# A change to a kernel

A Trainium2 kernel in Tile. Each change is traced through the code before it is run; then its result is given, and at the end why.

## The inputs

From the reference program:

~~~python
D_MODEL = 1024
BATCH = 1
SEQ = 512
DEPTH = 1
HEAD_DIM = 64
A_HEADS = 6
A_BRANCHES = ((128, 1), (512, 4), (2048, 16))
B_HEADS = 4
B_KEY_DIM = 32
B_VAL_DIM = 64
B_GATE_RANK = 16
B_GATE_TAU = 16.0
B_CHUNK = 16
C_HEADS = 6
C_BLOCK = 256
C_TOPK = 3
C_QCHUNK = 16
REL_BUCKETS = 32
REL_MAX_DIST = 2048
D_FF = 4 * D_MODEL
EPS = 1e-6
NEG_INF = -1e30
A_WIDTH = A_HEADS * HEAD_DIM
B_QK = B_HEADS * B_KEY_DIM
B_WIDTH = B_HEADS * B_VAL_DIM
C_WIDTH = C_HEADS * HEAD_DIM
MIX_WIDTH = A_WIDTH + B_WIDTH + C_WIDTH
IN_SIZES = (A_WIDTH, A_WIDTH, A_WIDTH, B_QK, B_QK, B_WIDTH, B_WIDTH, B_GATE_RANK, C_WIDTH, C_WIDTH, C_WIDTH)
IN_WIDTH = sum(IN_SIZES)
D_RNN = 1280
RNN_BLOCK = 64
N_RNN_BLOCKS = D_RNN // RNN_BLOCK
CONV_WIDTH = 4
LRU_C = 8.0
N_HEADS_MLA = 16
QK_NOPE = 64
QK_ROPE = 32
V_HEAD = 64
Q_LORA = 384
KV_LORA = 256
ROPE_THETA = 10000.0
Q_BLOCK = 128
D_FF_2 = 2816
FFN_CONV = 3
D_IN = D_RNN + Q_LORA + KV_LORA + QK_ROPE + 2 * D_MODEL
def setup_inputs(seed=0):
    out = dict(first_inputs(seed))
    for name, value in second_inputs(seed + 1).items():
        if name != "x":
            out[name + "_2"] = value
    return out
def setup_inputs(seed=0):
    import zlib
    import numpy as np
    out = dict(_drawn_inputs(seed))
    spreads = {}
    factors = {'norm1_w': 3.622,
     'gla_b_a': 4.137,
     'gla_norm_w': 8.0,
     'norm2_w': 3.366,
     'final_norm_w': 2.829,
     'b_ada_2': 3.409,
     'norm1_g_2': 8.0,
     'conv_b_2': 7.486,
     'b_gate_a_2': 64.0,
     'b_gate_x_2': 64.0,
     'q_norm_g_2': 8.0,
     'w_uq_2': 3.319,
     'kv_norm_g_2': 8.0,
     'norm2_g_2': 8.0,
     'ffn_conv_b_2': 33.593,
     'final_g_2': 7.708}
    for name, (base, spread) in spreads.items():
        noise = np.random.default_rng([zlib.crc32(name.encode()), seed]).standard_normal(out[name].shape)
        drawn = base * np.exp(spread * noise) if base else spread * noise
        out[name] = __import__('jax').numpy.asarray(drawn.astype(out[name].dtype))
    for name, factor in factors.items():
        out[name] = (out[name] * factor).astype(out[name].dtype)
    return out
~~~

## The kernel

This version passes the check below. Parts that the changes do not touch are left out, as marked.

~~~python
import math
from contextlib import ExitStack
import numpy as np
import concourse.bass as bass
import concourse.tile as tile
from concourse import mybir
from concourse._compat import with_exitstack
F32 = mybir.dt.float32
R32 = mybir.dt.float32r
I32 = mybir.dt.int32
AF = mybir.ActivationFunctionType
ALU = mybir.AluOpType
PSUM = bass.MemoryType.PSUM
P = 128
S = 512
NT = S // P
D = 1024
KD = D // P
# ... lines 19 to 24 left out
X0, QL0, KVL0, KR0, GR0, GM0 = 0, 1280, 1664, 1920, 1952, 2976
# ... lines 26 to 38 left out
VCOL = {}
# ... lines 40 to 45 left out
C_ID, C_BLK, C_VM, C_BO, C_SEL, C_CAUS = 0, 128, 256, 264, 392, 516
C_INVF, C_SGN = 1028, 1029
NCST = 1030
def _constants():
# ... lines 50 to 68 left out
    m = ((d >= 0) & (d <= 128)).astype(np.float64) + ((d >= 0) & (d % 4 == 0)) + ((d >= 0) & (d % 16 == 0))
    add = np.zeros((12, 640), np.float32)
    add[:6] = np.where(m > 0, np.log(np.maximum(m, 1)), NEG)
# ... lines 72 to 77 stand in the diff
    def __init__(self):
        self.at = dict(PE=0.0, DVE=0.0, ACT=0.0, POOL=0.0, SP=0.0)
        self.ready, self.last = {}, {}
        self.table = None
        self.banks = []
# ... lines 83 to 85 left out
    def of(self, tile):
        return self.ready.get(tile.tensor.name, 0.0)
# ... lines 88 to 91 left out
            self.last[tile.tensor.name] = (self.bank_free(self.banks[i]), "DVE")
# ... lines 93 to 135 left out
        on = [nm(a) for a in outs]
# ... lines 137 to 162 left out
class Engine:
    def __init__(self, clock, real, key):
        self.clock, self.real, self.key = clock, real, key
    def __getattr__(self, op):
        fn = getattr(self.real, op)
# ... lines 168 to 172 left out
class Side:
    def __init__(self, st, gen):
        self.st, self.gen, self.need, self.over = st, gen, (), False
    def peek(self):
        t = 0.0
        for n in self.need:
            if n == "b":
                t = max(t, self.st.ck.banks_free(2))
            elif callable(n):
                if not n():
                    return INF
            elif isinstance(n, float):
                t = max(t, n)
            else:
                t = max(t, self.st.ck.of(n))
        return t
    def step(self):
        try:
            n = next(self.gen)
            self.need = n if isinstance(n, tuple) else () if n is None else (n,)
# ... lines 193 to 199 stand in the diff
        self.loaded = self.split = 0
    def add(self, job):
        job.c0 = len(self.chunks)
        self.chunks += job.chunks
# ... lines 204 to 206 left out
    def ahead(self, upto):
        upto = min(upto, len(self.chunks))
        while self.split < upto:
# ... lines 210 to 212 left out
            self.chunks[self.split].cut()
            self.split += 1
    def start(self):
# ... lines 216 to 224 stand in the diff
        s.step()
        if s.over:
            self.sides.remove(s)
    def pump(self):
        at = self.ck.at
# ... lines 230 to 249 stand in the diff
            if ok():
                return
            self.idle()
    def drain(self, s):
        self.until(lambda: s.over)
    def flush(self):
        late, self.late = self.late, []
        for fn in late:
            fn()
# ... lines 259 to 270 stand in the diff
            for c, ready, fn in j.atoms():
                self.ahead(j.c0 + c + 1)
                while True:
# ... lines 274 to 278 left out
                    if at["PE"] >= r:
                        self.pump()
                        break
                fn()
# ... lines 283 to 289 stand in the diff
            if j.guard:
                self.guards.append(j.guard)
class Chunk:
    def __init__(self, load, cut):
        self.load, self.cut = load, cut
class Job:
    pre = guard = None
# ... lines 297 to 302 stand in the diff
        _body(ctx, tc, I, out, dbg or {})
def _body(ctx, tc, I, out, dbg):
    nc = tc.nc
    ck = Clock()
    V, A, G, T, SP = (Engine(ck, e, k) for e, k in ((nc.vector, "DVE"), (nc.scalar, "ACT"), (nc.gpsimd, "POOL"),
                                                      (nc.tensor, "PE"), (nc.sync, "SP")))
    cnt = [0]
    def tl(pool, shape, dt=F32, tag=None, **kw):
        cnt[0] += 1
        return pool.tile(list(shape), dt, tag=tag, name=f"{tag}_{cnt[0]}", **kw)
    def f(ap):
        return ap.bitcast(F32)
    cp = ctx.enter_context(tc.tile_pool(name="cp", bufs=1))
    wp = ctx.enter_context(tc.tile_pool(name="wp", bufs=PART_BUFS))
    ap_ = ctx.enter_context(tc.tile_pool(name="actp", bufs=ACT_BUFS))
# ... lines 318 to 327 left out
    def col(name, i=0, n=1):
        return cols[:, VCOL[name] + i:VCOL[name] + i + n]
# ... lines 330 to 336 left out
    st = Stream(ck)
    ALL = slice(0, S)
    HALVES = (slice(0, S // 2), slice(S // 2, S))
    def act_tile():
        return tl(ap_, [P, 2, S], R32, tag="act")
    def bank(w=S):
        b = tl(pp, [P, w], tag="b")
        ck.new_bank(b)
        return b
    def mm3(ps, wh, wl, xh, xl, first, last):
        T.matmul(ps, wh, xh, start=first, stop=False)
        T.matmul(ps, wh, xl, start=False, stop=False)
        T.matmul(ps, wl, xh, start=False, stop=last)
    def chunk(W, k0, nk, segs):
        tot = sum(s[1] for s in segs)
        c = Chunk(None, None)
        def load():
# ... lines 354 to 364 left out
        c.load, c.cut = load, cut
        return c
    def pieces(W, kt0, n, segs):
        tot = sum(s[1] for s in segs)
        parts = -(-n // min(8, 1024 // tot))
        per = -(-n // parts)
        out_ = []
        for k in range(0, n, per):
            nk = min(per, n - k)
            out_ += [(len(range(0, k, per)), j) for j in range(nk)]
        return [chunk(W, kt0 + k, min(per, n - k), segs) for k in range(0, n, per)], out_
    class Feat(Job):
        def __init__(self, W, kt0, n, seglists, acts, evacs, pre=None, guard=None, halves=False,
                     after=None):
            self.pre, self.acts, self.evacs, self.guard, self.after = pre, acts, evacs, guard, after
            self.n = n
# ... lines 381 to 392 stand in the diff
            for h, sl in enumerate(self.spans):
                if h:
                    st.late += self.ends(0)
                acts = self.acts[h] if isinstance(self.acts, tuple) else self.acts
# ... lines 397 to 410 stand in the diff
            banks, sl = self.banks[h], self.spans[h]
            h %= len(self.spans)
            more = [lambda: self.after(h)] if self.after else []
            return [lambda e=e, ps=ps: e(ps, sl) for e, ps in zip(self.evacs, banks)] + more
    class Tok(Job):
        need = NT
        def __init__(self, W, n, segs, acts, evac, pre=None, guard=None):
# ... lines 418 to 422 left out
        def atoms(self):
            w = self.w
            for k in range(self.n):
                ci, j = self.where[k]
# ... lines 427 to 429 left out
                for t in range(NT):
                    def fn(c=c, j=j, k=k, t=t):
# ... lines 432 to 442 left out
    def split(dst, src):
        A.copy(dst[0], src)
        V.tensor_sub(dst[1], src, f(dst[0]))
    def split_scaled(dst, src, s):
        A.activation(dst[0], src, AF.Copy, scale=s)
        V.scalar_tensor_tensor(dst[1], src, s, f(dst[0]), ALU.mult, ALU.subtract)
    def parts(t, r0=0, r1=P):
        return t[r0:r1, 0, :], t[r0:r1, 1, :]
    def dump(name, tiles, two=False):
# ... lines 452 to 459 left out
    w2c = I["w_in_2"][0]
# ... lines 461 to 464 left out
    box = {}
    def col_means(acc, sl=ALL):
        t0, t1 = sl.start // P, sl.stop // P
        ps = bank()
# ... lines 469 to 473 left out
        A.activation(r, src, AF.Sqrt, bias=epst, scale=1.0 / n)
# ... lines 475 to 482 left out
    def spread(pool, dg, tag, bufs=1):
        n = dg.shape[1]
        ps = bank(n * P)
# ... lines 486 to 489 left out
    def add_sq(acc, src, pool, first, scale=1.0, sl=ALL):
# ... lines 491 to 496 left out
    done = {}
    def after_scores(*ids):
        return lambda: all((i, "s") in done for i in ids)
    def after_values(*ids):
# ... lines 501 to 507 stand in the diff
        @staticmethod
        def off(i):
# ... lines 510 to 533 left out
        def turn(self, h, j):
# ... lines 535 to 538 left out
                T.transpose(pb[:, P * (i - j):P * (i - j) + P], h["p"][:, o:o + P], ident)
            tt = tl(self.pool, [P, 2, n], R32, tag=f"pt{j}", bufs=1)
# ... lines 541 to 557 stand in the diff
            before = None
            for h in self.live:
                if h["app"] == NT:
# ... lines 561 to 567 stand in the diff
                n = len(h["norm"])
                if n < len(h["exp"]):
                    yield h["exp"][n], self.norm, (h, n)
                s = len(h["exp"])
                if s < NT:
                    yield max(b2, ck.of(h["q"]()), ck.of(h["k"]())), self.scores, (h, s)
                before = h
            if self.wait and sum(len(h["pt"]) < NT for h in self.live) < 2 and len(self.live) < 3:
                h = self.wait[0]
                if (not self.live or len(self.live[-1]["exp"]) == NT) and h["ready"]():
                    yield max(b2, ck.of(h["q"]()), ck.of(h["k"]())), self.begin, (h,)
        def begin(self, h):
            self.live.append(self.wait.pop(0))
            h.update({"exp": [], "norm": [], "pt": [], "app": 0})
            self.scores(h, 0)
        def peek(self):
            return min([p[0] for p in self.parts()] + [INF])
        def step(self):
            now = ck.at["PE"] + st.SLACK
            can = list(self.parts())
            _, fn, args = next((p for p in can if p[0] <= now), min(can, key=lambda p: p[0]))
# ... lines 589 to 591 left out
    sp = stc.enter_context(tc.tile_pool(name="st", bufs=1))
# ... lines 593 to 600 left out
        c0 = VCOL[names[0]]
# ... lines 602 to 620 left out
        ps = bank()
# ... lines 622 to 624 left out
    for t in range(NT):
        junk = tl(sp, [P, D], tag="junk", bufs=2)
        ss = tl(sp, [P, 1], tag="ss", bufs=4)
        A.activation(junk, xts[t], AF.Square, accum_out=ss)
        A.activation(ss, ss, AF.Sqrt, bias=epst, scale=1.0 / D)
# ... lines 630 to 636 stand in the diff
        vt = gl((P, NT, 256), "vtok", 1)
        al = gl((P, NT, 16), "alr", 1)
        for t in range(NT):
            A.copy(vt[:, t, :], pss[t][:, :256])
# ... lines 641 to 644 left out
        A.activation(t, ps, AF.Copy, scale=float(32 ** -0.5))
# ... lines 646 to 686 left out
    def gla():
# ... lines 688 to 690 left out
        ps = bank()
# ... lines 692 to 696 left out
        ps = bank()
# ... lines 698 to 701 left out
        A.activation(u, u, AF.Exp, scale=-1.0)
        A.activation(u, u, AF.Ln, bias=1.0)
# ... lines 704 to 715 left out
        A.activation(ke, ke, AF.Exp, scale=1.0 / 16)
# ... lines 717 to 721 left out
        A.activation(qe, B, AF.Exp, scale=1.0 / 16)
        yield ke, "b"
        ps = bank()
# ... lines 725 to 752 left out
        q_ = []
# ... lines 754 to 792 left out
        po = [bank().rearrange("p (n h i) -> p n h i", n=8, h=4) for _ in range(2)]
# ... lines 794 to 812 left out
        for t in range(NT):
            r = 64 * (t % 2)
            for h in range(4):
                src = po[t // 2][r:r + 64, :, h, :]
                dst = os_[h // 2][64 * (h % 2):64 * (h % 2) + 64, t * P:(t + 1) * P].rearrange("p (n i) -> p n i", i=16)
# ... lines 818 to 830 left out
        for j in range(2):
# ... lines 832 to 837 left out
            V.tensor_scalar(nw, col("gla_norm_w", j), 0.5, None, ALU.mult)
            V.scalar_tensor_tensor(o_, o_, nw, box["sil", j], ALU.mult, ALU.mult)
            a = act_tile()
# ... lines 841 to 846 stand in the diff
    def head1(key, j):
        kind, pr = divmod(key, 3)
        mb = (0, 5)[kind] + pr
        def load():
            tb = tl(box["at"], [P, S], tag="tb", bufs=3)
            G.dma_start(tb, bias_src(6 * kind + 2 * pr + j))
            return tb
# ... lines 854 to 868 stand in the diff
    def b1(shape=(P, S), tag="u", bufs=2):
        return tl(box["b1"], shape, tag=tag, bufs=bufs)
    def load_xraw(m):
        t = box["xraw", m] = tl(box["xr"], [P, NT, P], tag="xraw", bufs=3)
# ... lines 873 to 890 left out
    def close_mixing():
        dump("mix", mix, True)
        atc.close()
        box["b1"] = b1c.enter_context(tc.tile_pool(name="b1", bufs=1, side="right", reuse_waits="tile"))
# ... lines 895 to 900 left out
        ps = col_means(acc)
# ... lines 902 to 905 left out
        box[key] = spread(box["b1"], dg, "R")
# ... lines 907 to 928 left out
    for g in range(4):
        hid = [None] * 8
        for ms in groups(8, 2 if g == 0 else 1):
            ff_jobs.append(Feat(wf1, 0, KD, [[(P * (8 * g + m), P)] for m in ms], h2, [ev_ff1(hid, m) for m in ms],
                                guard=lambda: "R1" in box))
# ... lines 934 to 943 stand in the diff
        cact = tl(cp, [P, KD], tag="cact")
        A.activation(cact, col("c_2", 0, 8), AF.Tanh, scale=0.5)
        V.scalar_tensor_tensor(cact, cact, 1.0, col("c_2", 0, 8), ALU.add, ALU.mult)
        V.tensor_scalar(cact, cact, 0.5, None, ALU.mult)
        raws = {}
        def fetch(i):
            g, kk = divmod(i, 4)
            raws[i] = b1((P, 2, S), "wada", 3)
            G.dma_start(raws[i], wada[kk * 256:(kk + 1) * 256, g * S:(g + 1) * S].rearrange("(k p) m -> p k m", p=P))
        fetch(0)
        fetch(1)
        old = None
        for i in range(49):
            g, kk = divmod(i, 4)
            if i + 2 < 48:
                fetch(i + 2)
            if i < 48:
                yield raws[i], ck.at["PE"] + 4000.0
            if kk == 0 and old is not None:
                yield old, "b"
                ps = bank()
                for j in range(4):
                    T.matmul(ps[:, j:j + 1], old[:, P * j:P * j + P], ones[:, 0:1], start=True, stop=True)
                V.tensor_add(modc[:, 4 * g - 4:4 * g], ps[:, :4], col("b_ada_2", 4 * g - 4, 4))
            if i == 48:
                break
            if kk == 0:
                macc = b1(tag="macc")
            for j in range(2):
                k = 2 * kk + j
                if k == 0:
                    V.tensor_scalar(macc, raws[i][:, j, :], cact[:, 0:1], None, ALU.mult)
                else:
                    V.scalar_tensor_tensor(macc, raws[i][:, j, :], cact[:, k:k + 1], macc, ALU.mult, ALU.add)
            raws.pop(i)
            old = macc
# ... lines 980 to 998 stand in the diff
        V.tensor_scalar(fg, sc, 1.0, None, ALU.add)
        for g in gains:
            V.tensor_mul(fg, fg, g)
        return fg
    def between(h):
        sl = HALVES[h]
        yield lambda: "mod" in box, box["acc1"], box["acc2"], "b"
        if h == 0:
            box["fg"] = mod_gain(SC1, col("norm1_g_2", 0, 8), col("final_norm_w", 0, 8))
        p1, p2 = col_means(box["acc1"], sl), col_means(box["acc2"], sl)
        r1 = box["r1", h] = rstd(box["b1"], p1, D, "rc")
        r2 = b1((P, NT // 2), "r2", 2)
        V.tensor_mul(r2, r1, r1)
        V.tensor_mul(r2, p2, r2)
        A.activation(r2, r2, AF.Sqrt, bias=epst, scale=1.0 / D)
        V.reciprocal(r2, r2)
        V.tensor_mul(r2, r2, r1)
        dg = spread_diag(box["b1"], r2)
        yield dg, "b"
        Rn = spread(box["b1"], dg, "Rn", 2)
        yield Rn
        yield from shifted_norm(box["b1"], x1, box["fg"], Rn, SH1, h3, h3h, h, sl)
        if all(a is not None for a in h3):
            dump("h3", h3, True)
            st.side(after_between())
    def after_between():
# ... lines 1025 to 1030 left out
        for m in range(KD):
            for h, sl in enumerate(HALVES):
                V.scalar_tensor_tensor(x1[m][:, sl], x1[m][:, sl], col("final_norm_w", m), R1[h], ALU.mult, ALU.mult)
# ... lines 1034 to 1063 stand in the diff
        V.reciprocal(sb, sb)
        V.tensor_mul(sa, sa, sb)
# ... lines 1066 to 1087 stand in the diff
            V.scalar_tensor_tensor(ang, kk, -c, ang, ALU.mult, ALU.add)
        V.tensor_scalar(ang, ang, 3.1415925, -3.1415925, ALU.min, ALU.max)
        hpi = tl(kp, [P, 1], tag="hpi")
# ... lines 1091 to 1093 left out
        A.activation(ang, ang, AF.Abs)
        A.activation(cos, ang, AF.Sin, bias=hpi, scale=-1.0)
        yield sin
        V.tensor_scalar(sin, sin, cst[:, C_SGN:C_SGN + 1], None, ALU.mult)
# ... lines 1098 to 1159 stand in the diff
                yield rs_[n]
                V.scalar_tensor_tensor(ms_[n], rs_[n], 1.0, ms_[n], ALU.add, ALU.mult)
                V.tensor_tensor(ms_[n], ms_[n], zz, ALU.max)
            yield ms_[1]
# ... lines 1164 to 1169 left out
            for n, b in enumerate(bs):
                yield rs_[n]
                y = act_tile()
                split((y[:, 0, :], y[:, 1, :]), rs_[n])
# ... lines 1174 to 1180 stand in the diff
    def ev_gm(m):
        def e(ps, sl):
            t = tl(box["ml"], [P, S], tag="sgo", bufs=2)
            A.activation(t, ps, AF.Tanh, scale=0.5)
            G.dma_start(sg_dram[m], t)
        return e
    def ev_prnn(m):
        def e(ps, sl):
            t = box["gr", m]
            V.scalar_tensor_tensor(t, t, 1.0, ps, ALU.add, ALU.mult)
            G.dma_start(t1_dram[m], t)
        return e
    def ev_lat(key, n, name):
        def e(pss):
# ... lines 1195 to 1203 left out
            if key == 1:
                kr = box["kr"] = tl(box["rn"], [P, NT, 4, 32], tag="kr", bufs=1)
                for t in range(NT):
                    A.copy(kr[:, t], pss[t][:, w:w + 32].unsqueeze(1).to_broadcast([P, 4, 32]))
            box["lat", key] = raw
        return e
# ... lines 1210 to 1228 stand in the diff
    caus = cst[:, C_CAUS:C_CAUS + S]
    ym = [None] * KD
    qn, kvn = [None] * 3, [None] * 2
    def rotate(pool, ps, scale, o):
        xq, sw = tl(pool, [P, S], tag="ro", bufs=2), tl(pool, [P, S], tag="ro", bufs=2)
        A.activation(xq, ps, AF.Copy, scale=scale)
        V.stream_shuffle(sw, xq, list(range(16, 32)) + list(range(16)))
        V.tensor_mul(xq, xq, box["cos"])
        V.tensor_mul(sw, sw, box["sin"])
# ... lines 1238 to 1241 left out
        ps = bank()
# ... lines 1243 to 1249 left out
    def latents():
        for key, dst, name in ((0, qn, "q_norm_g_2"), (1, kvn, "kv_norm_g_2")):
# ... lines 1252 to 1263 left out
        mp = box["ml"] = mlc.enter_context(tc.tile_pool(name="ml", bufs=1, side="right", reuse_waits="tile"))
        box["qz"] = [tl(mp, [P, 2, S], R32, tag=f"qz{j}") for j in range(4)]
        kz = box["kz2"] = [tl(mp, [P, 2, S], R32, tag=f"kz{j}") for j in range(4)]
        krot = box["krot"]
        for j in range(4):
            G.memset(f(box["qz"][j])[UQ[j]:UQ[j] + 32], 0.0)
            G.memset(f(kz[j])[UQ[j]:UQ[j] + 32], 0.0)
            split(parts(kz[j], RQ[j], RQ[j] + 32), krot[RQ[j]:RQ[j] + 32, :])
        box["mla"] = True
        st.side(Attention(mp, [head2(h) for h in range(16)]))
    def ev_rope(g):
        def e(ps, sl):
            qr = box["qr", g] = tl(box["ml"], [P, S], tag="qr", bufs=1)
            rotate(box["ml"], ps, -qs, qr)
        return e
    def ev_qn(g, pr):
        def e(ps, sl):
            qr = box["qr", g]
            for j in range(2):
# ... lines 1283 to 1289 stand in the diff
            for j in range(2):
                split(parts(box["kz2"][2 * pr + j], 64 * j, 64 * j + 64), ps[64 * j:64 * j + 64, :])
            box["kn", g, pr] = True
        return e
    def ev_v2(g):
        def e(pss):
            vs = [tl(ap_, [P, 2, NT, P], R32, tag="act") for _ in range(2)]
            for t in range(NT):
                for pr in range(2):
                    split((vs[pr][:, 0, t, :], vs[pr][:, 1, t, :]), pss[t][:, P * pr:P * pr + P])
            for pr in range(2):
                box["vp", g, pr] = vs[pr]
        return e
# ... lines 1303 to 1320 stand in the diff
        v = Tok(wukv, 2, [(128 * (h0 + j) + 64, 64) for j in range(4)], kvn, ev_v2(g),
                guard=after_values(*range(max(4 * g - 6, 0), 4 * g - 2)) if g else None)
        qk = []
# ... lines 1324 to 1344 left out
    def open_ff():
# ... lines 1346 to 1348 left out
        box["ff"] = ffc.enter_context(tc.tile_pool(name="ff", bufs=1, side="right", reuse_waits="tile"))
# ... lines 1350 to 1379 left out
            add_sq(box["acc"], x3[m], box["ff"], m == 0, sl=sl)
        return e
# ... lines 1382 to 1388 stand in the diff
            box["fg2"] = mod_gain(SC2, col("norm2_g_2", 0, 8))
        sl = HALVES[h]
        yield box["acc"], "b"
        rc = rstd(box["ff"], col_means(box["acc"], sl), D, "rc")
        dg = spread_diag(box["ff"], rc)
        yield dg, "b"
        R = spread(box["ff"], dg, "R", 2)
        yield R
        yield from shifted_norm(box["ff"], x3, box["fg2"], R, SH2, h4, h4h, h, sl)
        if h:
            dump("merged", mg, True)
            dump("x3", x3)
    def ev_up(hid, j, c):
        def conv(ps, ct, sl):
            y = ff("cv", 4)
            A.activation(y, ps, AF.Identity, scale=col("ffn_conv_w_2", 88 + ct), bias=col("ffn_conv_b_2", ct))
            V.scalar_tensor_tensor(y[:, 1:], ps[:, :S - 1], col("ffn_conv_w_2", 44 + ct), y[:, 1:], ALU.mult, ALU.add)
            V.scalar_tensor_tensor(y[:, 2:], ps[:, :S - 2], col("ffn_conv_w_2", ct), y[:, 2:], ALU.mult, ALU.add)
            return y
# ... lines 1408 to 1454 left out
        for ms in groups(8, 2) if not last else ((0, 1), (2,), (3,), (4,), (5,)):
# ... lines 1456 to 1478 left out
        ps = bank()
# ... lines 1480 to 1488 left out
        ps = bank()
# ... lines 1490 to 1497 left out
    box["gl"] = glc.enter_context(tc.tile_pool(name="gl", bufs=1, side="left", reuse_waits="tile"))
    box["at"] = atc.enter_context(tc.tile_pool(name="at", bufs=1, side="right", reuse_waits="tile"))
    box["wa2"] = gl((16, P), "wa2", 1)
    G.dma_start(box["wa2"], I["gla_w_a2"][0])
    box["kz"] = [tl(box["at"], [P, 2, S], R32, tag=f"kz{j}") for j in range(2)]
    for j in range(2):
        G.memset(f(box["kz"][j])[64 * (1 - j):64 * (1 - j) + 64], 0.0)
    dump("h1", h1, True)
    st.side(gla())
    st.side(Attention(box["at"], [head1(key, j) for key in range(6) for j in range(2)]))
    st.run(jobs1 + wo_jobs + ff_jobs)
    st.flush()
    xrc.close()
    st.side(krope())
    st.run(p4_jobs)
    st.flush()
    st.side(latents())
# ... lines 1515 to 1527 left out
def kernel(**inputs):
# ... lines 1529 to 1537 left out
    for name, a in given.items():
        a = _np.ascontiguousarray(a)
        arrays[f"in_{name}_dram"] = a
        args[name] = nc.dram_tensor(f"in_{name}_dram", a.shape, _mybir.dt.from_np(a.dtype), kind="ExternalInput").ap()
    outs = []
    for i, (shape, dtype) in enumerate(_OUTS):
        dt = _mybir.dt.from_np(_np.dtype(dtype))
        outs.append(nc.dram_tensor(f"out_{i}_dram", shape, dt, kind="ExternalOutput").ap())
# ... lines 1546 to 1549 left out
~~~

## The check

Each version is built for the chip and then run in the instruction-level simulator with its race detector on. The run must end, and the outputs must be finite and agree with the reference within bounds. A version can fail by a data race, a semaphore race, a deadlock, NaN or inf, wrong values, a read of memory that it has not written, or a refusal by the build. The simulator fills memory that was never written with NaN and refuses most reads of bytes that still belong to an earlier tile. Tile gives a tile its slot at its first write; tiles of one tag take their slots in the order in which the code first writes them, while other ready work may be reordered; a deadlock over slots is found when the kernel is built.

## Change 1, to the kernel above

~~~diff
--- before.py
+++ after.py
@@ -72,6 +72,7 @@
     add[6:] = np.where(d >= 0, 0.0, NEG)
     return c, onehot, add
 RAW_BUFS, PART_BUFS, ACT_BUFS, BANKS = 3, 4, 20, 8
+LIMIT, SHORT = 6000.0, 1200.0
 INF = float("inf")
 class Clock:
     TABLES = {AF.Exp: "e", AF.Tanh: "e", AF.Ln: "l", AF.Sqrt: "q", AF.Sin: "s"}
@@ -193,7 +194,7 @@
         except StopIteration:
             self.over = True
 class Stream:
-    SLACK, BACKLOG = 100.0, 2500.0
+    SLACK = 100.0
     def __init__(self, ck):
         self.ck = ck
         self.chunks, self.jobs, self.sides, self.late, self.guards = [], [], [], [], []
@@ -216,9 +217,10 @@
         while self.loaded < min(RAW_BUFS, len(self.chunks)):
             self.chunks[self.loaded].load()
             self.loaded += 1
-    def side(self, s):
+    def side(self, s, limit=LIMIT):
         if not hasattr(s, "peek"):
             s = Side(self, s)
+        s.limit = limit
         self.sides.append(s)
         return s
     def step(self, s):
@@ -230,20 +232,21 @@
         again = True
         while again:
             again = False
-            if max(at["DVE"], at["ACT"]) > at["PE"] + self.BACKLOG:
-                return
+            behind = max(at["DVE"], at["ACT"]) - at["PE"]
             for s in self.sides:
-                if s.peek() <= at["PE"] + self.SLACK:
+                if behind <= s.limit and s.peek() <= at["PE"] + self.SLACK:
                     self.step(s)
                     again = True
                     break
     def idle(self, until=INF):
+        if self.late and not self.guards:
+            self.flush()
+            return
         at = self.ck.at
-        t = min([s.peek() for s in self.sides] + [until])
+        busy = max(at["DVE"], at["ACT"])
+        t = min([max(s.peek(), busy - s.limit) for s in self.sides] + [until])
         assert t < INF, "nothing left to run"
         at["PE"] = max(at["PE"], t)
-        if max(at["DVE"], at["ACT"]) > at["PE"] + self.BACKLOG:
-            at["PE"] = min(until, max(at["DVE"], at["ACT"]) - self.BACKLOG)
     def until(self, ok):
         while True:
             self.pump()
@@ -259,12 +262,12 @@
     def run(self, jobs):
         at = self.ck.at
         for j in jobs:
+            for g in self.guards:
+                self.until(g)
+            self.guards = []
             if j.pre:
                 self.flush()
                 j.pre()
-            for g in self.guards:
-                self.until(g)
-            self.guards = []
             self.until(lambda: self.ck.banks_free(j.need) < INF)
             j.begin()
             n = 0
@@ -283,7 +286,7 @@
                 n += 1
                 if n == 1:
                     self.flush()
-                if n % 4 == 2:
+                if n % 4 == 2 and j.whole():
                     self.ahead(min(j.c0 + c + 3, j.c0 + c + 1 + PART_BUFS - j.held) if j.held > 1 else j.c0 + c + 3)
             self.flush()
             self.late += j.ends()
@@ -297,6 +300,8 @@
     held = 1
     need = 1
     chunks = ()
+    def whole(self):
+        return True
 def body(tc, I, out, dbg=None):
     with ExitStack() as ctx:
         ctx.enter_context(tc.manual_schedule())
@@ -381,12 +386,13 @@
             self.sets = []
             self.chunks = []
             self.spans = HALVES if halves else (ALL,)
-            for segs in seglists:
-                cs, where = pieces(W, kt0, n, segs)
-                self.sets.append((len(self.chunks), where))
-                self.chunks += cs
-            self.held = len(self.chunks) if len(seglists) > 1 or halves else 1
+            got = [pieces(W, kt0, n, segs) for segs in seglists]
+            self.chunks = [c for cs in zip(*[g[0] for g in got]) for c in cs]
+            self.sets = [[(len(got) * ci + i, j) for ci, j in where] for i, (_, where) in enumerate(got)]
+            self.held = len(self.chunks) if halves else len(got)
             self.need = len(self.sets) * len(self.spans)
+        def whole(self):
+            return not isinstance(self.acts, tuple) or self.acts[1][-1] is not None
         def begin(self):
             self.banks = [[bank(s.stop - s.start) for _ in self.sets] for s in self.spans]
         def atoms(self):
@@ -397,14 +403,14 @@
                 for k in range(self.n):
                     if acts[k] is None:
                         st.until(lambda: acts[k] is not None)
-                    for (c0, where), ps in zip(self.sets, self.banks[h]):
+                    for where, ps in zip(self.sets, self.banks[h]):
                         ci, j = where[k]
-                        c = self.chunks[c0 + ci]
+                        c = self.chunks[ci]
                         def fn(c=c, j=j, ps=ps, k=k, sl=sl, a=acts[k]):
                             mm3(ps, c.hi[:, j, :], c.lo[:, j, :], a[:, 0, sl], a[:, 1, sl], k == 0, k == self.n - 1)
                         def ready(c=c, a=acts[k]):
                             return max(ck.of(c.hi), ck.of(c.lo), ck.of(a))
-                        yield c0 + ci, ready, fn
+                        yield ci, ready, fn
                         if h and k == 0:
                             st.flush()
         def ends(self, h=-1):
@@ -501,7 +507,7 @@
         return lambda: all((i, "o") in done for i in ids)
     class Attention:
         def __init__(self, pool, heads):
-            self.pool, self.wait, self.live = pool, list(heads), []
+            self.pool, self.wait, self.live, self.po = pool, list(heads), [], None
         @property
         def over(self):
             return not self.wait and not self.live
@@ -541,17 +547,23 @@
             split((tt[:, 0, :], tt[:, 1, :]), pb[:, :n])
             h["pt"].append(tt)
         def apply(self, h, j):
+            r = h["r"]
             if j == 0:
-                h["po"] = bank()
+                if r == 0:
+                    self.po = bank()
+                h["po"] = self.po
             tt = h["pt"][j]
             vh, vl = h["v"](j)
-            mm3(h["po"][:, P * j:], vh, vl, tt[:, 0, :], tt[:, 1, :], j == 0, j == NT - 1)
+            mm3(h["po"][r:r + 64, P * j:], vh[:, r:r + 64], vl[:, r:r + 64], tt[:, 0, :], tt[:, 1, :], j == 0, j == NT - 1)
             h["app"] += 1
+            if j == NT - 1:
+                done[h["id"], "o"] = True
+                if r == 0:
+                    self.live.remove(h)
         def put(self, h):
-            r, dst = h["r"], h["dst"]()
-            split((dst[r:r + 64, 0, :], dst[r:r + 64, 1, :]), h["po"][r:r + 64, :])
-            h["done"]()
-            done[h["id"], "o"] = True
+            dst = act_tile()
+            split((dst[:, 0, :], dst[:, 1, :]), h["po"])
+            h["done"](dst)
             self.live.remove(h)
         def parts(self):
             b2 = ck.banks_free(2)
@@ -561,7 +573,7 @@
                     yield ck.of(h["po"]), self.put, (h,)
                 elif h["app"] < len(h["pt"]):
                     j = h["app"]
-                    yield max(ck.of(h["pt"][j]), b2 if j == 0 else 0.0), self.apply, (h, j)
+                    yield max(ck.of(h["pt"][j]), b2 if j == 0 and h["r"] == 0 else 0.0), self.apply, (h, j)
                 j = len(h["pt"])
                 if len(h["norm"]) == NT and j < NT and (before is None or before["app"] > j):
                     yield max(h["norm"][-1], b2), self.turn, (h, j)
@@ -630,7 +642,7 @@
         V.reciprocal(ss, ss)
         V.tensor_scalar(xt[:, t, :], xts[t], ss, None, ALU.mult)
     mix = [None] * 8
-    glc, atc, xrc = (ExitStack() for _ in range(3))
+    glc, atc, xrc, kpc, rnc, mlc = (ExitStack() for _ in range(6))
     def gl(shape=(P, S), tag="ta", bufs=6):
         return tl(box["gl"], shape, tag=tag, bufs=bufs)
     def ev_btok(pss):
@@ -841,6 +853,7 @@
             split((a[:, 0, :], a[:, 1, :]), o_)
             mix[3 + j] = a
         glc.close()
+        box["kp"] = kpc.enter_context(tc.tile_pool(name="kp", bufs=1, side="left", reuse_waits="tile"))
         box["xr"] = xrc.enter_context(tc.tile_pool(name="xr", bufs=1, side="left", reuse_waits="tile"))
         for m in range(3):
             load_xraw(m)
@@ -854,15 +867,10 @@
         def v(jt):
             a = box["v", kind, pr]
             return a[:, 0, jt, :], a[:, 1, jt, :]
-        def dst():
-            if ("mix", mb) not in box:
-                box["mix", mb] = act_tile()
-            return box["mix", mb]
-        def finished():
-            if j == 1:
-                mix[mb] = box["mix", mb]
+        def finished(a):
+            mix[mb] = a
         return dict(id=(1, key, j), ready=lambda: ("k", key) in box and ("v", kind, pr) in box, q=lambda: box["q", key],
-                    load=load, k=lambda: box["kz"][j], v=v, dst=dst, done=finished, r=64 * j)
+                    load=load, k=lambda: box["kz"][j], v=v, done=finished, r=64 * j)
     b1c = ExitStack()
     x1 = [None] * KD
     h2 = [None] * KD
@@ -934,10 +942,11 @@
         for ms in groups(8, 2):
             ff_jobs.append(Feat(wf2, 8 * g, KD, [[(P * m, P)] for m in ms], hid, [ev_ff2(g, m) for m in ms]))
     ff_jobs[-2:] = [Feat(wf2, 24, KD, [[(P * m, P)] for m in (6, 7)], hid, [ev_ff2(3, m) for m in (6, 7)], halves=True,
-                         after=lambda h: st.side(between(h)))]
+                         after=lambda h: st.side(between(h), SHORT))]
     def start_ff():
         st.side(norm_chain("R1"))
-        st.side(modulation())
+        st.side(rnn_setup(), SHORT)
+        st.side(modulation(), SHORT)
     ff_jobs[0].pre = start_ff
     wada = I["w_ada_2"][0]
     def modulation():
@@ -980,19 +989,26 @@
         box["mod"] = True
     SH1, SC1, GA1, SH2, SC2, GA2 = (modc[:, 8 * j:8 * j + 8] for j in range(6))
     h3, h3h = [None] * KD, ([None] * KD, [None] * KD)
-    kpc, rnc, mlc = ExitStack(), ExitStack(), ExitStack()
     def shifted_norm(pool, x, fg, R, sh, dst, halves, h, sl):
-        for m in range(KD):
-            other = halves[1 - h][m]
-            tile_ = act_tile() if other is None else other
-            t = tl(pool, [P, S // 2], tag="uh", bufs=4)
-            V.scalar_tensor_tensor(t, x[m][:, sl], fg[:, m:m + 1], R, ALU.mult, ALU.mult)
-            a = tile_[:, :, sl]
-            A.activation(a[:, 0, :], t, AF.Identity, bias=sh[:, m:m + 1])
-            V.scalar_tensor_tensor(a[:, 1, :], t, sh[:, m:m + 1], f(a[:, 0, :]), ALU.add, ALU.subtract)
-            halves[h][m] = tile_
-            if other is not None:
-                dst[m] = tile_
+        old = None
+        for m in range(KD + 1):
+            new = None
+            if m < KD:
+                other = halves[1 - h][m]
+                tile_ = act_tile() if other is None else other
+                t = tl(pool, [P, S // 2], tag="uh", bufs=4)
+                V.scalar_tensor_tensor(t, x[m][:, sl], fg[:, m:m + 1], R, ALU.mult, ALU.mult)
+                new = m, t, tile_
+            if old:
+                i, u, tile_ = old
+                a = tile_[:, :, sl]
+                V.scalar_tensor_tensor(a[:, 1, :], u, sh[:, i:i + 1], f(a[:, 0, :]), ALU.add, ALU.subtract)
+                halves[h][i] = tile_
+                if halves[1 - h][i] is not None:
+                    dst[i] = tile_
+            if new:
+                A.activation(new[2][:, 0, sl], t, AF.Identity, bias=sh[:, m:m + 1])
+            old = new
             yield
     def mod_gain(sc, *gains):
         fg = tl(cp, [P, KD], tag="fg", bufs=2)
@@ -1034,30 +1050,26 @@
             G.dma_start(x2_dram[m], x1[m])
             yield
         b1c.close()
-        box["kp"] = kpc.enter_context(tc.tile_pool(name="kp", bufs=1, side="left", reuse_waits="tile"))
         box["rn"] = rnc.enter_context(tc.tile_pool(name="rn", bufs=1, side="right", reuse_waits="tile"))
-        yield from rnn_setup()
+        gw = box["gw"] = [tl(box["rn"], [P, 2, P], tag=f"gw{j}") for j in range(2)]
+        for g in gw:
+            G.memset(g, 0.0)
         box["rnn"] = True
     def rt(tag, bufs=2, w=S):
         return tl(box["rn"], [P, w], tag=tag, bufs=bufs)
     def rnn_setup():
         kp = box["kp"]
-        cos, sin = tl(kp, [P, S], tag="cos"), tl(kp, [P, S], tag="sin")
-        box["cos"], box["sin"] = cos, sin
-        nz, zz = rt("nz", 1), rt("zz", 1)
-        box["nz"], box["zz"] = nz, zz
-        gw = box["gw"] = [tl(box["rn"], [P, 2, P], tag=f"gw{j}") for j in range(3)]
-        for g in gw:
-            G.memset(g, 0.0)
-        posi = tl(box["rn"], [P, S], I32, tag="r", bufs=2)
+        cos, sin, nz, zz = (tl(kp, [P, S], tag=t) for t in ("cos", "sin", "nz", "zz"))
+        box["cos"], box["sin"], box["nz"], box["zz"] = cos, sin, nz, zz
+        posi = b1(tag="macc").bitcast(I32)
         pos = I["positions_2"]
         G.dma_start(posi, bass.AP(tensor=pos.tensor, offset=pos.offset, ap=[[0, P], [1, S]]))
         lru = col("lru_param_2", 0, 10)
-        sa, sb, sc = (tl(box["rn"], [P, 10], tag=f"c8{j}") for j in range(3))
-        c8h, c8n, ba, bx = (tl(box["rn"], [P, 10], tag=f"c9{j}") for j in range(4))
+        sa, sb, sc, c8h, c8n, ba, bx = (tl(kp, [P, 10], tag=f"c8{j}") for j in range(7))
         box["c8"] = c8h, c8n, ba, bx
         A.activation(sa, lru, AF.Abs)
         A.activation(sa, sa, AF.Exp, scale=-1.0)
+        yield sa
         V.tensor_scalar(ba, col("b_gate_a_2", 0, 10), 0.5, None, ALU.mult)
         V.tensor_scalar(bx, col("b_gate_x_2", 0, 10), 0.5, None, ALU.mult)
         V.tensor_scalar(sb, sa, 2.0, None, ALU.add)
@@ -1066,22 +1078,25 @@
         V.tensor_mul(sb, sa, sa)
         V.memset(sc, 1.0 / 19)
         for n in (17, 15, 13, 11, 9, 7, 5, 3, 1):
+            yield ck.at["PE"] + 2000.0
             V.tensor_mul(sc, sc, sb)
             V.tensor_scalar(sc, sc, 1.0 / n, None, ALU.add)
+        yield
         V.tensor_mul(sc, sc, sa)
         V.tensor_scalar(sa, lru, -1.0, 0.0, ALU.mult, ALU.max)
         V.scalar_tensor_tensor(sc, sc, 2.0, sa, ALU.mult, ALU.add)
         V.tensor_scalar(c8h, sc, -4.0, None, ALU.mult)
         V.tensor_scalar(c8n, sc, 4.0, None, ALU.mult)
-        yield posi
-        ang, kk = rt("i"), rt("a")
+        yield posi, ck.at["PE"] + 5000.0
+        ang, kk = b1(tag="macc"), b1(tag="macc")
         V.tensor_copy(ang, posi)
         V.tensor_scalar(zz, ang, 0.0, 1e-30, ALU.is_equal, ALU.max)
         V.tensor_scalar(nz, ang, 0.0, None, ALU.not_equal)
+        yield ck.at["PE"] + 5000.0
         V.tensor_scalar(ang, ang, cst[:, C_INVF:C_INVF + 1], None, ALU.mult)
         V.tensor_scalar(kk, ang, float(1 / (2 * math.pi)), 12582912.0, ALU.mult, ALU.add)
         V.tensor_scalar(kk, kk, 12582912.0, None, ALU.subtract)
-        yield
+        yield ck.at["PE"] + 5000.0
         c1 = 6.28125
         c2 = 2028.0 / 1048576.0
         for c in (c1, c2, 2 * math.pi - c1 - c2):
@@ -1098,62 +1113,67 @@
     yr = [None] * 10
     def ev_x(b):
         def e(ps, sl):
-            st.until(lambda: "rnn" in box)
             if sl.start == 0:
-                xr = box["xr", b] = rt("xr", 3, 516)
+                xr = box["xr", b] = tl(ap_, [P, 1024], tag="act")
                 G.memset(xr[:, 0:4], 0.0)
             A.copy(box["xr", b][:, 4 + sl.start:4 + sl.stop], ps)
             if sl.stop == S:
                 box["xr_", b] = box["xr", b]
         return e
     def load_gates(b):
-        g = box["gw"][b % 3]
+        g = box["gw"][b % 2]
         for j, nm in enumerate(("w_gate_a_2", "w_gate_x_2")):
             for half in range(2):
                 r = slice(64 * half, 64 * half + 64)
                 G.dma_start(g[r, j, r], I[nm][0][2 * b + half])
+    def conv():
+        yield lambda: "rnn" in box
+        gw = box["gw"]
+        for b in range(2):
+            load_gates(b)
+        for b in range(10):
+            yield lambda: ("xr_", b) in box and (b < 3 or ("xc_done", b - 3) in box) and (b < 2 or ("mm_done", b - 2) in box)
+            xr = box.pop(("xr_", b))
+            yield xr, gw[b % 2]
+            xc = rt("xc", 3)
+            V.tensor_scalar(xc, xr[:, 4:516], col("conv_w_2", 30 + b), col("conv_b_2", b), ALU.mult, ALU.add)
+            for k in (2, 1, 0):
+                V.scalar_tensor_tensor(xc, xr[:, 1 + k:513 + k], col("conv_w_2", 10 * k + b), xc, ALU.mult, ALU.add)
+            box["xr_done", b] = True
+            gs_ = tl(box["rn"], [P, 2, 2, P], R32, tag="gs", bufs=2)
+            A.copy(gs_[:, 0], gw[b % 2])
+            yield xc, gs_
+            xa = tl(box["rn"], [P, 2, S], R32, tag="xa", bufs=2)
+            A.copy(xa[:, 0, :], xc)
+            V.tensor_sub(gs_[:, 1], gw[b % 2], f(gs_[:, 0]))
+            if b + 2 < 10:
+                load_gates(b + 2)
+            yield xa
+            V.tensor_sub(xa[:, 1, :], xc, f(xa[:, 0, :]))
+            box["conv", b] = xc, gs_, xa
     def recurrence():
         yield lambda: "rnn" in box
-        nz, zz, gw = (box[k] for k in ("nz", "zz", "gw"))
+        nz, zz = (box[k] for k in ("nz", "zz"))
         c8h, c8n, ba, bx = box["c8"]
-        for b in range(2):
-            load_gates(b)
         for b0 in range(0, 10, 2):
             bs = (b0, b0 + 1)
-            xcs, xas, gss, rs_, is_, as_, ms_ = ([None] * 2 for _ in range(7))
+            rs_, is_, as_, ms_ = ([None] * 2 for _ in range(4))
             for n, b in enumerate(bs):
-                yield lambda: ("xr_", b) in box
-                xr = box.pop(("xr_", b))
-                yield xr, gw[b % 3]
-                xc = xcs[n] = rt("xc")
-                V.tensor_scalar(xc, xr[:, 4:516], col("conv_w_2", 30 + b), col("conv_b_2", b), ALU.mult, ALU.add)
-                for k in (2, 1, 0):
-                    V.scalar_tensor_tensor(xc, xr[:, 1 + k:513 + k], col("conv_w_2", 10 * k + b), xc, ALU.mult, ALU.add)
-                box["xr_done", b] = True
-                gs_ = gss[n] = tl(box["rn"], [P, 2, 2, P], R32, tag="gs", bufs=2)
-                A.copy(gs_[:, 0], gw[b % 3])
-                V.tensor_sub(gs_[:, 1], gw[b % 3], f(gs_[:, 0]))
-                yield xc
-                xa = xas[n] = tl(box["rn"], [P, 2, S], R32, tag="xa", bufs=2)
-                A.copy(xa[:, 0, :], xc)
-                if b + 2 < 10:
-                    load_gates(b + 2)
-                yield xa
-                V.tensor_sub(xa[:, 1, :], xc, f(xa[:, 0, :]))
-            for n, b in enumerate(bs):
-                g_, xa = gss[n], xas[n]
+                yield lambda: ("conv", b) in box
+                xc, g_, xa = box["conv", b]
                 yield g_, xa, lambda: ck.banks_free(3) <= ck.at["PE"]
                 pr, pi = bank(), bank()
                 mm3(pr, g_[:, 0, 0, :], g_[:, 1, 0, :], xa[:, 0, :], xa[:, 1, :], True, True)
                 mm3(pi, g_[:, 0, 1, :], g_[:, 1, 1, :], xa[:, 0, :], xa[:, 1, :], True, True)
+                box["mm_done", b] = True
                 rs_[n], is_[n], ms_[n], as_[n] = rt("r"), rt("i"), rt("m"), rt("a")
                 A.activation(rs_[n], pr, AF.Tanh, bias=ba[:, b:b + 1], scale=0.5)
                 A.activation(is_[n], pi, AF.Tanh, bias=bx[:, b:b + 1], scale=0.5)
+                A.activation(as_[n], rs_[n], AF.Exp, scale=c8h[:, b:b + 1], bias=c8h[:, b:b + 1])
                 A.activation(ms_[n], rs_[n], AF.Tanh, scale=c8n[:, b:b + 1], bias=c8n[:, b:b + 1])
-                A.activation(as_[n], rs_[n], AF.Exp, scale=c8h[:, b:b + 1], bias=c8h[:, b:b + 1])
-            for n, b in enumerate(bs):
-                yield as_[n]
-                V.scalar_tensor_tensor(is_[n], is_[n], 1.0, xcs[n], ALU.add, ALU.mult)
+                yield is_[n], as_[n]
+                V.scalar_tensor_tensor(is_[n], is_[n], 1.0, xc, ALU.add, ALU.mult)
+                box["xc_done", b] = True
                 V.tensor_mul(as_[n], as_[n], nz)
                 A.activation(rs_[n], as_[n], AF.Square)
             for n in range(2):
@@ -1174,7 +1194,6 @@
                 yr[b] = y
     def ev_gr(m):
         def e(ps, sl):
-            st.until(lambda: "rnn" in box)
             t = box["gr", m] = rt("sg", 4)
             A.activation(t, ps, AF.Tanh, scale=0.5)
         return e
@@ -1210,19 +1229,22 @@
     wuq, wukv = I["w_uq_2"][0], I["w_ukv_2"][0]
     wpr, wpm = I["w_proj_rnn_2"][0], I["w_proj_mla_2"][0]
     def grj(m):
-        return Feat(w2c, 0, KD, [[(GR0 + P * m, P)]], h3, [ev_gr(m)])
+        return Feat(w2c, 0, KD, [[(GR0 + P * m, P)]], h3, [ev_gr(m)], guard=lambda: "rnn" in box)
     def gmj(m):
         return Feat(w2c, 0, KD, [[(GM0 + P * m, P)]], h3, [ev_gm(m)])
     def xj(bs, **kw):
         return Feat(w2c, 0, KD, [[(X0 + P * b, P)] for b in bs], kw.pop("acts", h3), [ev_x(b) for b in bs],
-                    guard=lambda: "rnn" in box and all(b < 3 or ("xr_done", b - 3) in box for b in bs), **kw)
-    def prj(m):
-        return Feat(wpr, 0, 10, [[(P * m, P)]], yr, [ev_prnn(m)])
-    p4_jobs = [xj((0, 1), acts=h3h, halves=True), grj(0), xj((2,)), grj(1)]
+                    guard=lambda: all(b < 4 or ("xr_done", b - 4) in box for b in bs), **kw)
+    def prj(*ms):
+        return Feat(wpr, 0, 10, [[(P * m, P)] for m in ms], yr, [ev_prnn(m) for m in ms])
     lat_jobs = [Tok(w2c, KD, [(QL0, 384)], h3, ev_lat(0, 3, "q")), Tok(w2c, KD, [(KVL0, 288)], h3, ev_lat(1, 2, "kv"))]
-    p4_jobs += [xj((3,)), grj(2), xj((4,)), grj(3), xj((5,)), xj((6,)), lat_jobs[0], xj((7,)), xj((8,)), xj((9,)), lat_jobs[1]]
-    p4_jobs += [prj(0), grj(4), prj(1), grj(5), prj(2), grj(6), prj(3), grj(7)] + [prj(m) for m in range(4, 8)]
-    p4_jobs[0].pre = lambda: st.side(recurrence())
+    p4_jobs = [xj((0, 1), acts=h3h, halves=True), xj((2,)), xj((3,)), grj(0), xj((4,)), xj((5,)), grj(1), xj((6,)), xj((7,)),
+               grj(2), xj((8,)), xj((9,)), grj(3)] + lat_jobs
+    p4_jobs += [prj(0, 1), prj(2), grj(4), prj(3), grj(5), prj(4), grj(6), prj(5), grj(7), prj(6), prj(7)]
+    def start_p4():
+        st.side(conv())
+        st.side(recurrence())
+    p4_jobs[0].pre = start_p4
     RQ = [64, 0, 96, 32]
     UQ = [96, 32, 64, 0]
     qs = float(1.0 / math.sqrt(96))
@@ -1283,7 +1305,8 @@
                 q_, s_ = box["qz"][2 * pr + j], slice(64 * j, 64 * j + 64)
                 split_scaled((q_[s_, 0, :], q_[s_, 1, :]), ps[s_, :], -qs)
                 r = RQ[2 * pr + j]
-                split(parts(q_, r, r + 32), qr[r:r + 32, :])
+                A.copy(q_[r:r + 32, 0, :], qr[r:r + 32, :])
+                G.tensor_sub(q_[r:r + 32, 1, :], qr[r:r + 32, :], f(q_[r:r + 32, 0, :]))
         return e
     def ev_kn(g, pr):
         def e(ps, sl):
@@ -1303,18 +1326,13 @@
     def head2(h):
         g, hh = divmod(h, 4)
         pr, j = divmod(hh, 2)
-        def dst():
-            if ("ym", h // 2) not in box:
-                box["ym", h // 2] = act_tile()
-            return box["ym", h // 2]
-        def finished():
-            if j == 1:
-                ym[h // 2] = box["ym", h // 2]
+        def finished(a):
+            ym[h // 2] = a
         def v(jt):
             a = box["vp", g, pr]
             return a[:, 0, jt, :], a[:, 1, jt, :]
         return dict(id=h, ready=lambda: ("kn", g, pr) in box, q=lambda: box["qz"][hh], k=lambda: box["kz2"][hh],
-                    load=lambda: caus, v=v, dst=dst, done=finished, r=64 * j)
+                    load=lambda: caus, v=v, done=finished, r=64 * j)
     def group_jobs(g):
         h0 = 4 * g
         rope = Feat(wuq, 0, 3, [[(96 * (h0 + j) + 64, 32) for j in (1, 3, 0, 2)]], qn, [ev_rope(g)])
@@ -1382,7 +1400,7 @@
     wo2_jobs = [Feat(I["w_out_2"][0], 0, KD, [[(P * m, P)] for m in ms], mg, [ev_wo2(m) for m in ms])
                 for ms in ((0, 1, 2), (3,), (4,), (5,))]
     wo2_jobs += [Feat(I["w_out_2"][0], 0, KD, [[(P * m, P)] for m in (6, 7)], mg, [ev_wo2(m) for m in (6, 7)], halves=True,
-                      after=lambda h: st.side(norm2(h)))]
+                      after=lambda h: st.side(norm2(h), SHORT))]
     wup, wdn = I["w_up_2"][0], I["w_down_2"][0]
     def norm2(h):
         if h == 0:
~~~

### Trace

1. The hunks, in order.
- `LIMIT, SHORT`, `side(limit)`, `pump`, `idle`: pacing of issue order; `idle` may flush late evacuations.
- `run`: guards now come before `j.pre`; `ahead` is gated by `whole()`.
- `Feat`: chunks interleaved across sets; `held = len(got)` without halves; tag slots of `wp` (PART_BUFS 4).
- `Attention.apply/put/parts`: two heads share one PSUM bank `self.po`, at rows `r:r+64`.
- Pool `kp` opened at the end of `gla`, below `xr` on the left.
- `head1`, `head2`: `finished(a)` replaces `dst`.
- `start_ff`: `rnn_setup` and `modulation` both run as sides.
- `shifted_norm`: pipelined by one; tags "uh" (4) and "act".
- `after_between`: two `gw` tiles, memset.
- `rnn_setup`: `cos, sin, nz, zz`, `c8*` in `kp`; `posi, ang, kk` on `b1` tag "macc" (bufs 2).
- `ev_x`: `xr` on "act", [P,1024].
- `conv` split from `recurrence`; tags "xc" (3), "gs" (2), "xa" (2).
- `grj`, `xj`, `prj`, `p4_jobs`: new guards and order.
- `ev_qn`: low part on GpSimd. `norm2` gets SHORT.

2. `Feat` with two sets of two chunks gives the order s0c0, s1c0, s0c1, s1c1. The index `len(got)*ci + i` matches that list. For `prj(0,1)`: n=10, tot=128, parts=2, per=5, four chunks, two in use at a time, and `ahead(min(c0+c+3, c0+c+1+4-2))` keeps at most four live against PART_BUFS 4. It fits.

3. Shared `po`. Head r=0 writes partitions 0–63, head r=64 writes 64–127. The Trainium skill, "PSUM — Partial Sum Buffer", states that a first matmul clears bits only on the quadrants it writes, so r=64's `start` leaves r=0's sums alone. Both are column tiles with K=128. Does r=64 take the right bank? `turn` requires `before["app"] > j`, so r=64's apply 0 follows its partner's. The next r=0 head turns j=0 only after r=64's `app > 0`, by which time `h["po"] = self.po` is taken. `put` is offered only to r=64 heads, since r=0 leaves `live` at `j == NT-1`; r=64's turn 3 needs its partner's app 4 or removal. All 128 partitions are written before `put` reads them.

4. `G.tensor_sub` reads `qr` and `q_`, both tiles of the SBUF pool `ml`, at the same start partition r in {64, 0, 96, 32}. No PSUM operand is involved. Whether the builder takes an R32 output on GpSimd the Trainium skill does not say; it remains a possible refusal.

5. `shifted_norm`: m=0 writes t0 and hi0; m=1 writes t1, lo0, hi1; m=8 writes lo7 only. `t` at `A.activation(new[2]...)` is the current one, and `new[2]` is captured before `tile_` is rebound. Two "uh" tiles are live of 4. `halves[h][i]` is published after both parts exist.

6. `conv`: `xr[:, 0:4]` is memset and 4:516 copied; reads span 1:516. `load_gates(b+2)` overwrites `gw[b%2]` after both reads in program order, only on the diagonal blocks, so the zeros stay. "xc" b waits for `xc_done` b−3, "gs" and "xa" for `mm_done` b−2, matching 3 and 2 slots. In `p4_jobs` each `grj(m+4)` follows `prj(m)`, matching "sg" with 4.

7. Tag "macc", bufs 2 by the default of `b1(shape, tag, bufs=2)`. `rnn_setup` alone: `posi = b1(tag="macc")` is first written by `G.dma_start(posi, ...)`, in the first step. `ang` is first written by `V.tensor_copy(ang, posi)`, which is the last read of `posi`. `kk` is first written by `V.tensor_scalar(kk, ang, ...)`. Taken alone this is three tiles with two live: `posi` is free before `kk` is written.

8. Does `modulation` share the tag in the same period? It does: `macc = b1(tag="macc")` at `kk == 0`, and `start_ff` registers both sides together. Lifetime of macc g: first written at i=4g by `V.tensor_scalar(macc, raws[i]...)`, updated through i=4g+3, last read at i=4g+4 by `T.matmul(ps[:, j:j+1], old...)`, which is issued before macc g+1 is written. So from i=1 to i=48 one macc tile is live at every yield: the yields `raws[i], PE+4000` and `old, "b"` both come before the release.

9. Timing in the builder's clock. `rnn_setup` yields: `sa`, nine times PE+2000, one bare, then PE+5000, so `tensor_copy(ang, posi)` falls no earlier than about 23000 after `start_ff`. `kk` follows at 28000, and the reduction at 33000. `modulation` needs 48 yields of PE+4000, at least 192000. Its first macc is written at about 4000, or once its DMA is done if that is later. Both sides have the same limit SHORT, so backlog holds them alike; `rnn_setup` is polled first. The write of `ang` therefore falls inside `modulation`, near i=5, with macc1 (or a neighbour) half accumulated.

10. Slots at that point, in order of first write: posi (slot A), macc0 (slot B), macc1 (needs a slot; macc0's readers are issued before it, so B is freed), then `ang`. `V.tensor_copy(ang, posi)` needs a slot while `posi` holds A, and it is itself the reader that frees A. B is held by macc1, whose remaining writes `V.scalar_tensor_tensor(macc, raws[i][:, j, :], ...)` are issued later on the same VectorE. Three tiles are live on two slots.

11. Can reordering save it? `body` enters `tc.manual_schedule()`, and the Trainium skill, "PSUM — Partial Sum Buffer", states that the VectorE queue is strict FIFO, so macc1's updates sit behind the blocked copy. Suppose instead the builder moved them ahead: macc1 is finished and read, B goes to `ang`, `posi` frees A. Then within 5000 a next macc may be first written at most once; macc g+1 takes A if it comes before `kk`, and `kk` needs a slot with `ang` and a macc live, again three on two. Relief would again require hoisting later VectorE work, which in turn needs `raws` fetches and a PE matmul issued later. Under a kept order the cycle is firm: the copy waits for a slot, the slot waits for macc's last read, and that read waits on VectorE work behind the copy. If slots rotate strictly, macc1 would already wait for `posi`'s release, which is a later VectorE instruction, giving the same cycle sooner. What `reuse_waits="tile"` and the left-out lines do is not printed.

12. Could `rnn_setup` finish before macc0 is written? No: `modulation` starts at once and writes macc0 after 4000, long before 23000. Moving `kp` below `xr` keeps the stack order, since `xrc.close()` comes first. The space sum cannot be formed; `kp` grows by a little over 4 KiB and opens earlier, a possible refusal.

13. Weighing. The "macc" overlap holds on every schedule the pacing allows, and a slot cycle is found at build. It ranks above the possible refusals of steps 4 and 12, which rest on nothing printed. The attention, `conv` and `Feat` changes close. The forecast is a deadlock over the two "macc" slots.

Verdict before the run: it deadlocks (chance of passing: 12 in 100).

### Result

The version deadlocked.

~~~text
DeadlockException: Deadlock detected!
Tile wraw_625_3429 (needed by I-3430, InstDMACopy from kernel.py::170) is waiting for a slot of tag 'wraw' of pool 'wp' (bufs=3); all of that tag's slots are held by wraw_607_3300, wraw_610_3306, wraw_618_3383.
Tile macc_615_3371 (needed by I-3373, InstTensorCopy from kernel.py::170) is waiting for a slot of tag 'macc' of pool 'b1' (bufs=2); all of that tag's slots are held by macc_541_2943, macc_594_3238.
Tile wada_617_3378 (needed by I-3379, InstDMACopy from kernel.py::170) is waiting for a slot of tag 'wada' of pool 'b1' (bufs=3); all of that tag's slots are held by wada_595_3241, wada_602_3281, wada_613_3345.
If the tiles on a line above must be live at the same time, raise bufs= for their tag or give some of them another tag.
  line 1564, in kernel: with _tile.TileContext(nc) as tc:
~~~

## Trying a fix

Steps 8 to 10 found it: `macc_615_3371`, which the `InstTensorCopy` I-3373 needs, is `ang`; `macc_541_2943` and `macc_594_3238` are `posi` and a live `modulation` accumulator. The `wraw` and `wada` lines are likely stuck behind it. `kk` would be a third tile as well, so both temporaries need other storage.

~~~diff
--- before.py
+++ after.py
@@ -1062,5 +1062,5 @@
         cos, sin, nz, zz = (tl(kp, [P, S], tag=t) for t in ("cos", "sin", "nz", "zz"))
         box["cos"], box["sin"], box["nz"], box["zz"] = cos, sin, nz, zz
-        posi = b1(tag="macc").bitcast(I32)
+        posi = cos.bitcast(I32)
         pos = I["positions_2"]
         G.dma_start(posi, bass.AP(tensor=pos.tensor, offset=pos.offset, ap=[[0, P], [1, S]]))
@@ -1089,5 +1089,5 @@
         V.tensor_scalar(c8n, sc, 4.0, None, ALU.mult)
         yield posi, ck.at["PE"] + 5000.0
-        ang, kk = b1(tag="macc"), b1(tag="macc")
+        ang, kk = b1(tag="macc"), sin
         V.tensor_copy(ang, posi)
         V.tensor_scalar(zz, ang, 0.0, 1e-30, ALU.is_equal, ALU.max)
~~~

On "macc" only `ang` and one accumulator stay live, so two slots suffice. `posi` is dead before `cos` gets its result, and `kk` should be dead before `sin` is written; the left-out lines before `AF.Abs` likely hold that write. Both tiles already exist in `kp`, so space does not grow. The remaining risk is a second fault the deadlock hid, such as the space of the earlier `kp`, the R32 output on GpSimd, or another slot cycle in the new job order. Chance of passing: 70 in 100.

The patched version was refused by the build.

~~~text
DOES NOT COMPILE: (Matmult: I-1543)Source Kernel "kernel:"File "kernel.py",line 170 [INTERNAL_ERROR] [NCC_IXCG864] ISA check failed
 6# 0x0000563FE060459B in bin/walrus_driver
[cut]
~~~

### A second try, on top of the first

The deadlock is gone, so the first cause held; a refusal that it hid now shows. The message names a `Matmult`, I-1543, and an ISA check, with no tile, and its tail is cut. The number lies below the 2943 of the first "macc" tile. Of the matmuls that the change rewrote, only `mm3` in `Attention.apply` is likely that early. It now takes 64 weight columns and writes `h["po"][r:r + 64, P * j:]`; its operands are R32. The Trainium skill's page on PSUM says that float32r matmuls force the full column group, so an output starting at partition 64 likely cannot be encoded. Step 3 took this for a legal column tile. A full-width output would overwrite the partner's rows in one bank. The repair therefore supplies one bank per head, and keeps one tile per pair and `finished(a)`.

~~~diff
--- before.py
+++ after.py
@@ -508,5 +508,5 @@
     class Attention:
         def __init__(self, pool, heads):
-            self.pool, self.wait, self.live, self.po = pool, list(heads), [], None
+            self.pool, self.wait, self.live, self.pair = pool, list(heads), [], None
         @property
         def over(self):
@@ -551,18 +551,22 @@
             if j == 0:
                 if r == 0:
-                    self.po = bank()
-                h["po"] = self.po
+                    self.pair = []
+                h["pair"] = self.pair
+                h["po"] = bank()
             tt = h["pt"][j]
             vh, vl = h["v"](j)
-            mm3(h["po"][r:r + 64, P * j:], vh[:, r:r + 64], vl[:, r:r + 64], tt[:, 0, :], tt[:, 1, :], j == 0, j == NT - 1)
+            mm3(h["po"][:, P * j:], vh, vl, tt[:, 0, :], tt[:, 1, :], j == 0, j == NT - 1)
             h["app"] += 1
             if j == NT - 1:
                 done[h["id"], "o"] = True
-                if r == 0:
-                    self.live.remove(h)
         def put(self, h):
-            dst = act_tile()
-            split((dst[:, 0, :], dst[:, 1, :]), h["po"])
-            h["done"](dst)
+            r, pair = h["r"], h["pair"]
+            if not pair:
+                pair.append(act_tile())
+            dst = pair[0]
+            split((dst[r:r + 64, 0, :], dst[r:r + 64, 1, :]), h["po"][r:r + 64, :])
+            pair.append(r)
+            if len(pair) == 3:
+                h["done"](dst)
             self.live.remove(h)
         def parts(self):
@@ -574,5 +578,5 @@
                 elif h["app"] < len(h["pt"]):
                     j = h["app"]
-                    yield max(ck.of(h["pt"][j]), b2 if j == 0 and h["r"] == 0 else 0.0), self.apply, (h, j)
+                    yield max(ck.of(h["pt"][j]), b2 if j == 0 else 0.0), self.apply, (h, j)
                 j = len(h["pt"])
                 if len(h["norm"]) == NT and j < NT and (before is None or before["app"] > j):
~~~

The matmul regains the operands and full-height output of the version that passed, and each head again waits for `b2` before taking its bank. The pair list publishes a tile only after both halves are split. The new risk is pressure: each pair takes two banks again and its "act" tile is written earlier, under a changed job order. The refused matmul is inferred rather than named, and simulator faults may still be hidden, such as those of `G.tensor_sub`. Chance of passing: 76 in 100.

The patched version passed the check.

The pass confirms that the two slots suffice and that the refusal went with the rewritten `mm3`; it does not separate the 64-column weights from the output start at partition 64, and the patched version was not run on a chip. Both faults are cured. The heads' shared bank and the single split per pair are given up. That `kk` may use `sin` until its result is written was a guess at left-out lines.

## Why change 1 failed

The deciding rule comes from the check's description: a tile takes a slot at its first write, and the message shows the slots still held by tiles in use. In the kernel before the change these temporaries sat in `rn` under other tags and were written after "mod" was set, so among the printed lines "macc" served `modulation` alone.

The second fault has another rule. The Trainium skill, "PSUM — Partial Sum Buffer", states that float32r matmuls force `col_grp=0xf`, all four column groups. An output that starts at partition 64 likely has no encoding with that mask, so `po` likely cannot be filled by two such matmuls at different start partitions. This reading is inferred: the message gives no reason. Before the change each head had its own bank, the output started at partition 0 with the full weight width, and `put` picked the rows `r:r + 64`.

On a chip. The build stops while the instructions are being ordered, so no program exists and nothing reaches a chip.

The trace in hindsight. Step 10 decided the deadlock, with the lifetimes of steps 7 to 9 (9×2000+5000 = 23000). The message settles step 11's doubt: the builder did not hoist later VectorE work, and the strict-rotation variant did not occur, since the waiter is the copy. The meaning of `reuse_waits="tile"` stays unprinted, and step 9's "near i=5" was an estimate.

Step 3 treated the output at rows 64 to 127 as a legal column tile and stopped at the bits that `start` clears. The first try's run speaks against that: the build refused a matmul, and the refusal went when the full-height output came back. Step 13's "attention" among the changes that close was therefore too generous. Its bit argument for separate quadrants was never reached by a run.

The possible refusals of steps 4 and 12 did not occur: the patched version passed with `G.tensor_sub` and the earlier `kp` in place.

To carry over. When code is moved so that two generators interleave and both draw on one pool tag, count the tiles of that tag live at each first write against `bufs`. An instruction that writes a new tile while reading an older one of the same tag needs both slots by itself. When a matmul's output is moved to another start partition, check that its dtype permits that column tile, and not only what `start` clears.
